# A change to a kernel

A Trainium2 kernel in Tile. Each change is traced through the code before it is run; then its result is given, and at the end why.

## The inputs

From the reference program:

~~~python
D_MODEL = 1024
BATCH = 1
SEQ = 512
DEPTH = 1
GRID_W = 64
CTX_LEN = 256
HEAD_DIM = 64
ATTN_Q_HEADS = 8
ATTN_KV_HEADS = 2
ATTN_GROUP = ATTN_Q_HEADS // ATTN_KV_HEADS
WINDOW = 128
ATTN_BLOCK = 128
ROPE_BASE = 10000.0
DN_HEADS = 8
DN_HEAD_DIM = 64
CONV_W = 3
CHUNK = 64
N_DIR = 2
D_FF = 4 * D_MODEL
EPS = 1e-6
NEG_INF = -1e30
ATTN_WIDTH = ATTN_Q_HEADS * HEAD_DIM
KV_WIDTH = ATTN_KV_HEADS * HEAD_DIM
DN_WIDTH = DN_HEADS * DN_HEAD_DIM
IN_SPLITS = (ATTN_WIDTH, KV_WIDTH, KV_WIDTH, DN_WIDTH, DN_WIDTH, DN_WIDTH, DN_WIDTH,
             N_DIR * DN_HEADS, N_DIR * DN_HEADS, D_MODEL, D_MODEL)
IN_WIDTH = 4 * DN_WIDTH + ATTN_WIDTH + 2 * KV_WIDTH + 2 * N_DIR * DN_HEADS + 2 * D_MODEL
kernel_name = "hybrid_swa_gdn_dit_layer"
_drawn_inputs = setup_inputs
def setup_inputs(seed: int = 0) -> dict:
    key = jax.random.key(seed)
    ks = jax.random.split(key, 24)
    f32 = jnp.float32
    nrm = lambda k, shape, s: jax.random.normal(k, shape, f32) * s
    dt = jnp.exp(jax.random.uniform(ks[12], (DEPTH, N_DIR, DN_HEADS), f32, np.log(1e-3), np.log(1e-1)))
    return {
        "x": nrm(ks[0], (BATCH, SEQ, D_MODEL), 1.0),
        "c": nrm(ks[1], (BATCH, D_MODEL), 1.0),
        "ctx": nrm(ks[2], (BATCH, CTX_LEN, D_MODEL), 1.0),
        "c_ctx": nrm(ks[3], (D_MODEL,), 1.0),
        "w_ada": nrm(ks[4], (DEPTH, D_MODEL, 6 * D_MODEL), 0.5 * D_MODEL ** -0.5),
        "b_ada": nrm(ks[5], (DEPTH, 6 * D_MODEL), 0.02),
        "g_norm1": 1.0 + nrm(ks[6], (DEPTH, D_MODEL), 0.1),
        "w_in": nrm(ks[7], (DEPTH, D_MODEL, IN_WIDTH), D_MODEL ** -0.5),
        "q_norm_g": 1.0 + nrm(ks[8], (DEPTH, HEAD_DIM), 0.1),
        "k_norm_g": 1.0 + nrm(ks[9], (DEPTH, HEAD_DIM), 0.1),
        "attn_sink": nrm(ks[10], (DEPTH, ATTN_Q_HEADS), 0.5),
        "conv_w": nrm(ks[11], (DEPTH, CONV_W, 3 * DN_WIDTH), CONV_W ** -0.5),
        "a_log": jnp.log(jax.random.uniform(ks[13], (DEPTH, N_DIR, DN_HEADS), f32, 1.0, 16.0)),
        "dt_bias": dt + jnp.log(-jnp.expm1(-dt)),
        "dn_norm_g": 1.0 + nrm(ks[14], (DEPTH, DN_HEAD_DIM), 0.1),
        "w_br_attn": nrm(ks[15], (DEPTH, ATTN_WIDTH, D_MODEL), ATTN_WIDTH ** -0.5),
        "w_br_dn": nrm(ks[16], (DEPTH, DN_WIDTH, D_MODEL), DN_WIDTH ** -0.5),
        "w_out": nrm(ks[17], (DEPTH, D_MODEL, D_MODEL), D_MODEL ** -0.5),
        "g_norm2": 1.0 + nrm(ks[18], (DEPTH, D_MODEL), 0.1),
        "w_mlp1": nrm(ks[19], (DEPTH, D_MODEL, D_FF), D_MODEL ** -0.5),
        "w_mlp2": nrm(ks[20], (DEPTH, D_FF, D_MODEL), D_FF ** -0.5),
    }
def setup_inputs(seed=0):
    import zlib
    import numpy as np
    out = dict(_drawn_inputs(seed))
    spreads = {}
    factors = {'ctx': 3.959,
     'g_norm1': 2.722,
     'q_norm_g': 8.0,
     'k_norm_g': 8.0,
     'attn_sink': 8.0,
     'dn_norm_g': 5.387}
    for name, (base, spread) in spreads.items():
        noise = np.random.default_rng([zlib.crc32(name.encode()), seed]).standard_normal(out[name].shape)
        drawn = base * np.exp(spread * noise) if base else spread * noise
        out[name] = __import__('jax').numpy.asarray(drawn.astype(out[name].dtype))
    for name, factor in factors.items():
        out[name] = (out[name] * factor).astype(out[name].dtype)
    return out
~~~

## The kernel

This version passes the check below. Parts that the changes do not touch are left out, as marked.

~~~python
import heapq
import numpy as np
from contextlib import ExitStack
import concourse.bass as bass
import concourse.tile as tile
from concourse import mybir
from concourse._compat import with_exitstack
F32 = mybir.dt.float32
F32R = mybir.dt.float32r
BF16 = mybir.dt.bfloat16
AF = mybir.ActivationFunctionType
ALU = mybir.AluOpType
AX = mybir.AxisListType
PSUM = bass.MemoryType.PSUM
NU = 167
NWR, NWS = 2, 3
WAHEAD = 2
LODMA = 3, 19
FILL = 144, 28, 36, (8, 7, 3)
INV = 2, 12, 18, 0
QTS = 7, 5, 4, 7, 3, 6, 10, 7
CO = 1
LEAD = 0
ATT = 32
NHALF = 3
NONES, NWAIT = 30, 8
AHEAD = 2
LATE = 3
HPAUSE = 2
FPAUSE, CPAUSE = 12, 12
NPL = ()
WEARLY = 0
SIGNAL = 120
ND1 = 3
NGD = 5
P = 128
D = 1024
KT = D // P
SEQ = 512
CTX = 256
TOK = SEQ + CTX
HD = 64
NH = 8
CH = 64
HC = CH // 2
NCC = CTX // CH
NCL = SEQ // CH
NC_ = NCC + NCL
WINDOW = 128
EPS = 1e-6
NEG = -1e30
SET_L, SET_E, SET_S = "natural_log_exp_and_others", "exp_and_others", "silu_and_others"
TABLES = {AF.Ln: [SET_L], AF.Exp: [SET_L, SET_E], AF.Tanh: [SET_E, SET_S], AF.Silu: [SET_S]}
ZP, UP = (0, 0, 1, 1), (0, 1, 0, 1)
UORD, SORD = (0, 3, 1, 2), (0, 2, 1, 3)
UPOS, SPOS = [UORD.index(q) for q in range(4)], [SORD.index(q) for q in range(4)]
T_AK, T_AV, T_AQ, T_AB = 0, 1, 2, 6
T_DK, T_DV, T_DQ, T_DZ = 7, 11, 15, 19
T_GA, T_GD = 23, 31
N_IN = 39
class Buf:
    def __init__(self, arena, start, n, ap):
        self.arena, self.start, self.n, self.ap = arena, start, n, ap
    def __getitem__(self, k):
        return self.ap[k]
    def part(self, o, cols):
        u = self.arena.unit
        return Buf(self.arena, self.start + o // u, cols // u, self.ap[:, o:o + cols])
    def free(self):
        for i in range(self.start, self.start + self.n):
            assert self.arena.used[i]
            self.arena.used[i] = False
class Arena:
    def __init__(self, at, unit, n):
        self.at, self.unit, self.used, self.ptr = at, unit, [False] * n, 0
    def get(self, cols, keep=False):
        n, tot = -(-cols // self.unit), len(self.used)
        order = range(tot - n, -1, -1) if keep else [(self.ptr + i) % tot for i in range(tot)]
        for s in order:
            if s + n <= tot and not any(self.used[s:s + n]):
                break
        else:
            raise MemoryError(f"{cols} columns, {self.used.count(False)} units free")
        self.used[s:s + n] = [True] * n
        if not keep:
            self.ptr = (s + n) % tot
        return Buf(self, s, n, self.at(s * self.unit, cols))
@with_exitstack
def tile_layer(ctx: ExitStack, tc: tile.TileContext, I: dict, out: bass.AP, dbg=None):
    nc = tc.nc
    V, A, G, PE = nc.vector, nc.scalar, nc.gpsimd, nc.tensor
    low = -(-nc._sbuf_addr_for_side("left") // 32) * 32
    base = -(-low // 1024) * 1024
    nc.alloc_sbuf_tensor("arena", [P, NU * 256 + (base - low) // 4], F32, side="left")
    wp = ctx.enter_context(tc.tile_pool(name="wp", bufs=1))
    mats = ctx.enter_context(tc.tile_pool(name="mats", bufs=1))
    const = ctx.enter_context(tc.tile_pool(name="const", bufs=1))
    sb = ctx.enter_context(tc.tile_pool(name="sb", bufs=1))
    ps = ctx.enter_context(tc.tile_pool(name="ps", bufs=1, space=PSUM))
    uid = [0]
    def nm(s):
        uid[0] += 1
        return f"{s}_{uid[0]}"
    mem = Arena(lambda o, n: nc.alloc_sbuf_tensor_at(nm("m"), [P, n], F32, offset=base + o * 4).ap(), 256, NU)
    psum = ps.tile([P, 8 * 512], F32, name="banks")
    banks = Arena(lambda o, n: psum[:, o:o + n], 512, 8)
    def small(shape, name, dt=F32, bufs=4, tag=None):
        return sb.tile(shape, dt, tag=tag or name, bufs=bufs, name=nm(name))
    alloc, bank = mem.get, lambda n=1: banks.get(n * 512)
    def cload(key, shape, pool=const):
        t = pool.tile(list(shape), F32, name=f"c_{key}")
        nc.sync.dma_start(out=t, in_=I[key])
        return t
    def dump(key, ap):
        if dbg is not None and key in dbg:
            nc.sync.dma_start(out=dbg[key], in_=ap)
    r32 = lambda ap: ap.bitcast(F32R)
    f32_ = lambda ap: ap.bitcast(F32)
    bc = lambda ap, n: ap.unsqueeze(2).broadcast_to([ap.shape[0], ap.shape[1], n])
    nosync = mybir.DependencyInfo(mybir.DependencyClass.NoSync, mybir.DependencyReason.DATA)
    actg = {"set": None, "head": None, "ops": []}
    ties = []
    def tie(later, name):
        tc.add_manual_dep(later, name, nosync, reason="order")
        ties.append((later.name, name))
    def act(out_, in_, func, **kw):
        sets = TABLES.get(func)
        if sets and actg["set"] not in sets:
            head = A.preload_act_table_set(sets[0])
            for o in actg["ops"]:
                tie(head.ins, o.name)
            actg.update(set=sets[0], head=head.ins, ops=[head.ins])
        r = A.activation(out_, in_, func, **kw)
        if sets:
            tie(r.ins, actg["head"].name)
            actg["ops"].append(r.ins)
        return r
    cc = cload("cc", [P, KT, 2])
    prm = cload("prm", [P, 188])
    ones = mats.tile([P, P], F32, name="ones")
    V.memset(ones, 1.0)
    epsc = const.tile([P, 1], F32, name="epsc")
    V.memset(epsc, EPS)
    epsc4 = const.tile([P, 1], F32, name="epsc4")
    V.memset(epsc4, 4 * EPS)
    onec = const.tile([P, 1], F32, name="onec")
# ... lines 147 to 152 left out
    qgs = const.tile([P, 1], F32, name="qgs")
# ... lines 154 to 160 left out
    nsink = const.tile([P, 8], F32, name="nsink")
    V.tensor_scalar(nsink, sink, -1.0, None, op0=ALU.mult)
    def follow(later, earlier):
        tie(later.ins, earlier.ins.name)
    def split(src, hi, lo, eng=None):
        A.activation(r32(hi), src, AF.Copy)
        (eng or V).tensor_tensor(r32(lo), src, hi, op=ALU.subtract)
    wb_ = banks.get(512, True)
    for _ in range(NONES):
        PE.matmul(wb_[:, :P], ones, ones, start=True, stop=True)
# ... lines 171 to 175 left out
    bada1 = const.tile([P, KT], F32, name="bada1")
    V.tensor_scalar(bada1, bada[:, 8:16], 1.0, None, op0=ALU.add)
    def ada(kt):
        rp_ = banks.get(512, True)
        for half in range(2):
            wb = alloc(1024)
            nc.sync.dma_start(out=wb.ap, in_=I["wada1"][kt, half])
            for g in range(4):
                last[0] = PE.matmul(rp_[32 * g:32 * g + 32, :256], scond[:, half * 4 + g], wb[:, g * 256:(g + 1) * 256],
                                    start=(half == 0), stop=(half == 1))
            wb.free()
        return rp_
    last = [None]
    xs_, cs_ = alloc(8 * SEQ), alloc(8 * CTX)
    for k2 in range(KT // 2):
        nc.sync.dma_start(out=xs_[:, k2 * 1024:(k2 + 1) * 1024], in_=I["xT"][k2])
    modA = const.tile([P, KT, 2], F32, name="modA")
    modS = const.tile([P, KT, 2], F32, name="modS")
    def columns(kt, rp_):
        rb_ = alloc(256)
        A.activation(rb_.ap, rp_[:, :256], AF.Copy)
        rp_.free()
        mp_ = banks.get(512, True)
        mp = mp_[:, 0:4].rearrange("p (h n) -> p h n", h=2)
        for half in range(2):
            last[0] = PE.matmul(mp[:, half, :], rb_[:, half * P:(half + 1) * P], prm[:, 184:186], start=True, stop=True)
        if kt == 0:
            wb_ = banks.get(512, True)
            for _ in range(NWAIT):
                PE.matmul(wb_[:, :P], ones, rb_[:, :P], start=True, stop=True)
# ... lines 206 to 211 left out
    def wload(src, n=KT, bufs=None, late=False):
        raw = wp.tile([P, KT, P], F32, tag="wr", bufs=NWR, name=nm("wr"))[:, :n]
# ... lines 214 to 216 left out
        else:
            hi, lo = (wp.tile([P, KT, P], F32, tag=t, bufs=NWS, name=nm(t))[:, :n] for t in ("wh", "wl"))
# ... lines 219 to 227 left out
    def load_early():
        bb = alloc(1024), alloc(1024)
        ebufs.extend(bb)
        early.append((wload(I["win"][list(EARLY)[len(early)]], bufs=bb), bank(2)))
    def mm3(acc, w, xs, start=True, stop=True, ks=None):
        ks = list(range(len(xs))) if ks is None else ks
        n = len(ks)
        for i, k in enumerate(ks):
            xhi, xlo = xs[i]
            PE.matmul(acc, w[0][:, k, :], xhi, start=(start and i == 0), stop=False)
            PE.matmul(acc, w[0][:, k, :], xlo, start=False, stop=False)
            r = PE.matmul(acc, w[1][:, k, :], xhi, start=False, stop=(stop and i == n - 1))
        return r
    def modulate(t, src, r, sc, sh, hi, lo, eng=V):
        V.scalar_tensor_tensor(t, src, sc, r, op0=ALU.mult, op1=ALU.mult)
        upper[0] = A.activation(r32(hi), t, AF.Identity, bias=sh)
        eng.scalar_tensor_tensor(r32(lo), t, sh, hi, op0=ALU.add, op1=ALU.subtract)
        return r32(hi), r32(lo)
    rp0 = ada(0)
# ... lines 247 to 254 left out
    def norm1(src, nt, n, r, sq_after=None):
# ... lines 256 to 270 left out
        ss = bank()
        follow(PE.matmul(ss[:, :n], ones, tot[:, :n], start=True, stop=True), last[0])
        tot.free()
        act(r, ss[:, :n], AF.Ln, bias=epsc, scale=1.0 / D)
# ... lines 275 to 278 left out
    def features(kt):
        t = alloc(768)
        o, oc = kt * 1024, kt * 512
        if len(hx) == kt:
            hx.append(modulate(t[:, :512], xt[kt], rx, modA[:, kt, 0:1], modS[:, kt, 0:1],
                               H[:, o:o + 512], H[:, o + 512:o + 1024]))
        if len(normed) == 2:
            hc.append(modulate(t[:, 512:768], ct_[kt], rc, modA[:, kt, 1:2], modS[:, kt, 1:2],
                               HCb[:, oc:oc + 256], HCb[:, oc + 256:oc + 512]))
        t.free()
    def early_x(w, acc, k):
        return mm3(acc[:, :512], w, [hx[k]], start=(k == 0), stop=(k == KT - 1), ks=[k])
    normed = [norm1(xs_, 4, SEQ, rx)]
    follow(w0, normed[0])
# ... lines 293 to 297 left out
    low0 = early_x(*early[0], 0)
    follow(low0, last[0])
    last[0] = low0
    normed.append(norm1(cs_, 2, CTX, rc, hi0))
    for kt in range(KT):
        features(kt)
        if kt + AHEAD < KT:
            columns(kt + AHEAD, ada(kt + AHEAD))
        if len(early) < len(EARLY):
            load_early()
        for (w, acc), k0 in zip(early, EARLY.values()):
            for k in range(kt + 1) if kt == k0 else (kt,):
                if k or acc is not early[0][1]:
                    early_x(w, acc, k)
                mm3(acc[:, 512:768], w, [hc[k]], start=(k == 0), stop=(k == KT - 1), ks=[k])
    for b in ebufs + [xs_, cs_, rstd, scb]:
        b.free()
    ident = cload("ident", [P, P], mats)
    bones = cload("bones", [P, P], mats)
    identb = mats.tile([P, P], BF16, name="identb")
    V.tensor_copy(identb, ident)
    maskb = mats.tile([P, 2, P], BF16, name="maskb")
# ... lines 320 to 323 left out
    cs = alloc(1024, True)
    cost, sint = cs[:, :512], cs[:, 512:]
    nc.sync.dma_start(out=cost, in_=I["cost"])
    nc.sync.dma_start(out=sint, in_=I["sint"])
    selq = cload("selq", [64, 80])
# ... lines 329 to 342 left out
    wq += [(I["wbr"][1, ct], 4) for ct in range(8)] + [(I["wout"][ct], KT) for ct in range(8)]
    wq = [lambda a=a, i=i: wload(*a, late=LODMA[0] <= i < LODMA[1]) for i, a in enumerate(wq)]
    wn = [wq.pop(0)() for _ in range(WAHEAD)]
    def wnext():
        w = wn.pop(0)
        if wq:
            wn.append(wq.pop(0)())
        return w
    def in_tile_steps(ti, with_ctx):
        for (_, e), t in zip(early, EARLY):
            if t == ti:
                return e
        w = wnext()
        acc = bank(2 if with_ctx else 1)
        for k in range(KT):
            mm3(acc[:, :512], w, hx[k:k + 1], start=(k == 0), stop=(k == KT - 1), ks=[k])
            if with_ctx:
                mm3(acc[:, 512:768], w, hc[k:k + 1], start=(k == 0), stop=(k == KT - 1), ks=[k])
            if k < KT - 1:
                yield
        return acc
    def in_tile(ti, with_ctx):
        g = in_tile_steps(ti, with_ctx)
        while True:
            try:
                next(g)
            except StopIteration as e:
                return e.value
    def qk_norm(acc, n, gain, turn=False):
        t = alloc(1024)
        raw, sq = t[:, :n], t[:, 512:512 + n]
# ... lines 374 to 377 left out
        if turn:
            rot = alloc(512)
            V.stream_shuffle(rot.ap, raw, [(i + 16) % 32 for i in range(32)])
            V.tensor_tensor(raw, raw, cost, op=ALU.mult)
            V.tensor_tensor(rot.ap, rot.ap, sint, op=ALU.mult)
            V.tensor_tensor(raw, raw, rot.ap, op=ALU.add)
# ... lines 384 to 390 left out
    Q = [b.ap.rearrange("p (b j t) -> p b j t", b=4, j=4) for b in Qb]
    KH, KLo = [alloc(768, True), alloc(768, True)], [alloc(768, True), alloc(768, True)]
    VS = alloc(1536, True)
    own = [slice(0, 64), slice(64, 128)]
    for kv in range(2):
        G.memset(KLo[kv][own[1 - kv]], 0.0)
    def k_attn():
        acc = yield from in_tile_steps(T_AK, True)
# ... lines 399 to 401 left out
        for src, o in ((t[:, :512], slice(0, 512)), (t2[:, :CTX], slice(512, 768))):
            for kv, r in enumerate(own):
                for r2 in own:
                    A.activation(r32(KH[kv][r2, o]), src[r], AF.Copy)
                V.tensor_tensor(r32(KLo[kv][r, o]), src[r], KH[kv][r, o], op=ALU.subtract)
# ... lines 407 to 409 left out
    def v_attn():
# ... lines 411 to 418 left out
        p3, v3_ = pt[:, :768].rearrange("p (b c) -> p b c", b=6), VS.ap.rearrange("p (b c) -> p b c", b=6)
        for kv, r in enumerate(own):
            o = 128 * kv
            hi, lo = v3_[:, :, o + 64 * kv:o + 64 * kv + 64], v3_[:, :, o + 64 * (1 - kv):o + 64 * (1 - kv) + 64]
# ... lines 423 to 425 left out
    def q_attn(j):
        acc = yield from in_tile_steps(T_AQ + j, False)
        t = qk_norm(acc.ap, SEQ, qgs, True)
        acc.free()
        src = t[:, :512].rearrange("p (b t) -> p b t", b=4)
        for kv, r in enumerate(own):
            split(src[r], Q[kv][r, :, j, :], Q[kv][own[1 - kv], :, j, :])
        t.free()
        yield
    pkd = {}
    def span(qb):
        b0, b1 = max(qb - 1, 0), min(qb + 1, 3)
        nb = b1 - b0 + 1
        return b0, b1, nb, nb * P + CTX
    def scores(qb, kv):
        b0, b1, nb, n = span(qb)
        nl = nb * P
        l0 = 512 - nl
        ks = slice(b0 * P, (b1 + 1) * P)
        pkd[qb, kv] = probs, pks = [], []
        st = small([P, 4, 4], "st", bufs=4)
        nsk = nsink[:, kv * 4:kv * 4 + 4]
        mask = lambda loc: ((loc[:, :P], 0, qb > 0), (loc[:, nl - P:], 1, qb < 3))
        def masked(loc):
            ms = [m for m in mask(loc) if m[2]]
            for m in ms:
                PE.matmul(m[0], identb, maskb[:, m[1], :], start=False, stop=(m is ms[-1]))
        nj = 2 if nb == 2 else 1
        for j in range(0, 4, nj):
            if nb == 2:
                s = bank(2)
                both = lambda t: r32(t.rearrange("p (s k) -> p s k", k=2 * P)[:, b0 // 2:3:2 - b0 // 2])
                for x in range(2):
                    qa, sv = r32(Q[kv][:, qb, j + x, :]), s[:, x * 512:x * 512 + 512]
                    PE.matmul(sv, qa, both(KH[kv].ap), start=True, stop=False)
                    PE.matmul(sv, qa, both(KLo[kv].ap), start=False, stop=False)
                    masked(sv[:, :nl])
                svs = s.ap.rearrange("p (h k) -> p h k", h=2)
            else:
                s = bank(2)
                qa = r32(Q[kv][:, qb, j, :])
                loc, cx = s[:, l0:512], s[:, 512:768]
                PE.matmul(loc, qa, r32(KH[kv][:, ks]), start=True, stop=False)
                PE.matmul(cx, qa, r32(KH[kv][:, 512:]), start=True, stop=False)
                PE.matmul(loc, qa, r32(KLo[kv][:, ks]), start=False, stop=False)
                PE.matmul(cx, qa, r32(KLo[kv][:, 512:]), start=False, stop=True)
                masked(loc)
                svs = s[:, l0:768].rearrange("p (h k) -> p h k", h=1)
            js = slice(j, j + nj)
            V.tensor_reduce(st[:, 0, js], svs, axis=AX.X, op=ALU.max)
            V.scalar_tensor_tensor(st[:, 1, js], st[:, 0, js], -1.0, nsk[:, js], op0=ALU.mult, op1=ALU.min)
            if j % 2 == 0:
                pks.append(alloc(2 * n))
# ... lines 479 to 492 left out
    def outputs(qb, kv):
# ... lines 494 to 496 left out
        cols = [b0 + b for b in range(nb)] + [4, 5]
        last = None
        def values():
            i0, vs, ph = last
            for x, vo in enumerate(vs):
                i = i0 + x
                v = r32(VS[:, vo * 256 + kv * P:vo * 256 + (kv + 1) * P])
                PE.matmul(pv.ap, v, r32(ph[0][:, x * 512:x * 512 + 512]), start=(i == 0), stop=False)
                PE.matmul(pv.ap, v, r32(ph[1][:, x * 512:x * 512 + 512]), start=False, stop=(i == len(cols) - 1))
            for b in ph:
                b.free()
# ... lines 508 to 540 left out
    def weave(*work):
        done = [0] * len(work)
        while True:
            left = [(d / n, i) for i, (d, (_, n)) in enumerate(zip(done, work)) if d < n]
            if not left:
                break
            i = min(left)[1]
            next(work[i][0], None)
            done[i] += 1
    def conv(y, acc, ci):
        n = y.shape[-1]
        w = [cw[:, 3 * ci + j:3 * ci + j + 1] for j in range(3)]
        A.activation(y, acc, AF.Copy, scale=w[1])
        V.scalar_tensor_tensor(y[:, 1:], acc[:, :n - 1], w[0], y[:, 1:], op0=ALU.mult, op1=ALU.add)
        V.scalar_tensor_tensor(y[:, :n - 1], acc[:, 1:], w[2], y[:, :n - 1], op0=ALU.mult, op1=ALU.add)
    def silu2(y, x):
        t = alloc(x.shape[-1])
        act(t.ap, x, AF.Tanh, scale=0.5)
        V.scalar_tensor_tensor(y, t.ap, 1.0, x, op0=ALU.add, op1=ALU.mult)
        t.free()
# ... lines 561 to 575 left out
    nega = const.tile([16, 16], F32, name="nega")[:, :1]
# ... lines 577 to 596 left out
    def kv_tile(ti, ci, dst):
        acc = in_tile(ti, True)
        conv(dst[:, :SEQ], acc[:, :512], ci)
        conv(dst[:, SEQ:TOK], acc[:, 512:768], ci)
        acc.free()
# ... lines 602 to 606 left out
    def col(c):
        return SEQ + c * CH if c < NCC else (c - NCC) * CH
    NM = NC_ * 4
# ... lines 610 to 616 left out
    gtok, btok = (const.tile([P, 2, NM], F32, name=n) for n in ("gtok", "btok"))
# ... lines 618 to 621 left out
    gsp = const.tile([P, 2, 2, NM], F32, name="gsp")
    split(gtok, gsp[:, 0], gsp[:, 1])
    eg = const.tile([P, 5, NM], F32, name="eg")
    eG, tb, tbO = eg[:, 0:2], eg[:, 2:4], eg[:, 4]
    egl = const.tile([P, 2, NM], F32, name="egl")
# ... lines 627 to 638 left out
    bO = const.tile([P, NM], F32, name="bO")
# ... lines 640 to 643 left out
    ED = [alloc(1024, True) for _ in range(2)]
    EO = alloc(1024, True)
    NTO = [alloc(512, True) for _ in range(3)]
# ... lines 647 to 667 left out
        for _ in half_products(kk, gi, kT):
# ... lines 669 to 707 left out
    def fw(src, t):
        V.transpose(mat(t), src.rearrange("p (m i) -> p i m", i=HC))
    def bw(src, t):
        V.transpose(t.rearrange("p (j i) -> p i j", i=HC), src.rearrange("p (m i) -> p i m", i=HC))
    X, X3 = [], []
    def new_x(n):
        b = alloc(1024 * n, True)
        v = b.ap.rearrange("p (n r s) -> p n r s", n=n, s=HC)
        X.append((b, v))
        X3.extend(v[:, i] for i in range(n))
# ... lines 718 to 734 left out
    def back(dst, g, swap):
        V.transpose(dst.rearrange("p m i -> p i m"), X3[g].rearrange("p r s -> p s r") if swap else X3[g])
    def combine(nto, XTf, XRf, XTb, XRb, XAf, XAb, inplace, between=lambda: None):
# ... lines 738 to 748 left out
        XO = bank()
# ... lines 750 to 769 left out
    def strided(ap, *dims):
        return bass.AP(ap.tensor, ap.offset, [list(ap.ap[0]), *map(list, dims)])
# ... lines 772 to 784 left out
    KTM, VTM = [None] * 3, [None] * 3
    qT = []
    def q_tile(q):
        acc = yield from in_tile_steps(T_DQ + q, False)
        qT.append(alloc(SEQ, True))
        conv(qT[q].ap, acc.ap, 0 + q)
        acc.free()
        yield
    def mats():
        for q in range(4):
            l2n(kT[q].ap, 1.0, ((0, SEQ), (SEQ, TOK)), epsc)
            yield
        for gi in range(3):
            yield from chunk_mats(gi)
    def attn_in():
        yield from k_attn()
        for j in range(4):
            yield from q_attn(j)
        yield from v_attn()
# ... lines 804 to 817 left out
    def v_tile(q):
        vT.append(alloc(TOK, True))
        kv_tile(T_DV + q, 8 + q, vT[q])
    pre = []
    def invert_all():
        yield from invert(X[0], lowm.ap)
        pre.append(True)
        lowm.free()
        new_x(2)
        fw(neg[1].ap, X[1][0][:, :1024])
        bw(neg[2].ap, X[1][0][:, 1024:])
        neg[1].free()
        neg[2].free()
        yield
        yield from invert(X[1])
    inv = invert_all()
    def run_inv(n):
        for _ in range(n):
            next(inv, None)
    def seq(*fs):
        for f in fs:
            f()
            yield
# ... lines 841 to 845 left out
    XA = [None, None]
    v64 = lambda ap: ap.rearrange("p (m i) -> p m i", i=CH)
    def silu_v():
        for q in range(4):
            silu2(vT[q].ap, vT[q].ap)
    def to_tokens(dst, src, g):
        dst[g] = alloc(1024, True)
        tok_major(src, dst[g], range(4 * g, 4 * g + 4), ZP if dst is VTM else UP)
# ... lines 854 to 869 left out
        for kind, i in todo:
# ... lines 871 to 889 left out
    def q_tiles():
        for q in range(4):
            yield from q_tile(q)
        for n, _ in enumerate(gate_tiles(gates[:ND1])):
            if n % 3 == 2:
                yield
# ... lines 896 to 905 left out
    for _ in qts:
# ... lines 907 to 925 left out
    modT = const.tile([P, 4, 8], F32, name="modT")
    def late_mod(grp):
        for j in range(8):
            wa = alloc(1024)
            nc.sync.dma_start(out=wa.ap, in_=I["wada2"][grp, j])
            V.scalar_tensor_tensor(wa.ap, wa.ap, 0.5, scr.ap, op0=ALU.mult, op1=ALU.mult, accum_out=modT[:, grp, j:j + 1])
            wa.free()
            if j == 7:
                V.tensor_tensor(modT[:, grp], modT[:, grp], bada[:, 16 + 8 * grp:24 + 8 * grp], op=ALU.add)
            yield
    late = (x for grp in range(4) for x in late_mod(grp))
    late_n = [0]
    def filler():
        yield from br_a()
        yield from gate_tiles(gates[ND1:12 + NGD])
    fill = filler()
    def run_late(n):
        for _ in range(n):
            if late_n[0] < 24:
                late_n[0] += 1
                next(late)
    def run_fill(n):
        for _ in range(n):
            next(fill, None)
# ... lines 950 to 954 left out
    def chain_step(d, step):
        lat = step >= NCC
        c = step if d == 0 else NC_ - 1 - (step - NCC) if lat else NCC - 1 - step
        cl = c - NCC if lat else c
        S, last = state[d], step == NC_ - 1
        m4 = slice(c * 4, c * 4 + 4)
        z = zb[d]
# ... lines 962 to 967 left out
        if S is not None:
            for x, src in enumerate((kT, qT) if lat else (kT,)):
                for q in (0, 2, 1, 3):
                    for a in range(2):
# ... lines 972 to 975 left out
            R = Rb.ap
            V.tensor_tensor(hv2(by2(R)), hv2(zt[:, :, 0:128]), bc2(eG[:, d, m4]), op=ALU.mult)
            V.scalar_tensor_tensor(R, vt, -0.5, R, op0=ALU.mult, op1=ALU.add)
        else:
            R = vt
        yield
        u = zt[:, :, 256:384]
        def place(q):
            o = 512 * (UPOS[q] // 2) + 256 + 64 * (UPOS[q] % 2)
            return slice(o, o + HD)
        for q in (0, 1, 3, 2):
            for a in range(2):
                r = r2[a ^ ZP[q]]
                PE.matmul(z[r2[a ^ UP[q]], place(q)], XA[lat][d][r, (cl * 4 + q) * CH:(cl * 4 + q + 1) * CH],
                          R[r, q * HD:(q + 1) * HD], start=True, stop=True)
        if S is not None:
            Rb.free()
        if not last:
            uk = alloc(256)
            V.tensor_tensor(hv2(by2(uk.ap)), hv2(u), bc2(tb[:, d, m4]), op=ALU.mult)
# ... lines 996 to 1002 left out
        yield
        if not last:
            sn = zt[:, :, 384:512]
            for q in range(4):
# ... lines 1007 to 1022 left out
        if lat:
# ... lines 1024 to 1037 left out
            zqb.free()
    def steps(r):
        for step in r:
            both = [chain_step(d, step) for d in range(2)]
            for _ in range(3):
                for g in both:
                    next(g, None)
                yield
    def rest():
        for q in range(4):
            l2n(qT[q].ap, HD ** -0.5, ((0, SEQ),), epsc4)
            yield
        for g in (1, 2):
            to_tokens(VTM, vT, g)
            yield
        for t in vT:
            t.free()
        for g in (1, 2):
            to_tokens(KTM, kT, g)
            yield
    to_tokens(VTM, vT, 0)
    to_tokens(KTM, kT, 0)
    weave((steps(range(NCC)), 3 * NCC), (inv, 40), (fill, FILL[0]), (rest(), 9))
    for _ in inv:
        pass
# ... lines 1063 to 1085 left out
    IA = [alloc(2048, True), alloc(2048, True)]
# ... lines 1087 to 1094 left out
        for _ in half_products(qq, 1 + g, qT):
# ... lines 1096 to 1121 left out
    ot = ot_.ap.rearrange("p (c q v) -> p c q v", c=NCL, q=4)
    for n, _ in enumerate(steps(range(NCC, NC_))):
        run_fill(FILL[3][n % 3])
        if n % 3 == 1 and n < 3 * NCL // 2:
            run_late(1)
    for _ in fill:
# ... lines 1128 to 1159 left out
    for _ in gate_tiles(gates[12 + NGD:]):
        pass
    H.free()
    Y = [alloc(1024) for _ in range(8)]
# ... lines 1164 to 1184 left out
    def residual(ct, acc, cols):
        x = xn_[ct][:, cols]
        V.scalar_tensor_tensor(x, acc.ap[:, cols], gt1h[:, ct:ct + 1], x, op0=ALU.mult, op1=ALU.add)
        sq = ssq if ct == 0 else alloc(512)
        A.activation(sq[:, cols], x, AF.Square)
        if ct:
            V.tensor_tensor(ssq[:, cols], ssq[:, cols], sq[:, cols], op=ALU.add)
            sq.free()
# ... lines 1193 to 1203 left out
    MH = [[alloc(2048, True) for _ in range(2)] for _ in range(2)]
# ... lines 1205 to 1209 left out
    wfirst = []
    ts = []
    def norm(n):
        cols = halves[n]
        ssx = bank()
        PE.matmul(ssx[:, cols], ones, ssq[:, cols], start=True, stop=True)
        act(rx[:, cols], ssx[:, cols], AF.Ln, bias=epsc, scale=1.0 / D)
        ssx.free()
        act(rx[:, cols], rx[:, cols], AF.Exp, scale=-0.5)
        ts.append(alloc(2048))
        for kt in range(KT):
            modulate(ts[-1][:, kt * 256:kt * 256 + 256], xn_[kt][:, cols], rx[:, cols], mA[:, kt:kt + 1],
                     modT[:, 1, kt:kt + 1], f32_(mh[n][kt][0]), f32_(mh[n][kt][1]))
    first = []
    def load_first():
        for i in range(NHALF):
            bufs = [alloc(1024), alloc(1024)]
            first.append([bufs, wload(I["wm1"][i], bufs=bufs)])
    if WEARLY:
        load_first()
    for n, cols in enumerate(halves):
        for i in range(NHALF):
            if n and i == NHALF - 1:
                norm(0)
            mm3(accs[i][:, cols], wlast[i], cut(ys, cols))
            residual(8 - NHALF + i, accs[i], cols)
    for b in accs:
        b.free()
    if not WEARLY:
        load_first()
    for f in first:
        f.append(bank())
    for n, cols in enumerate(halves):
        for i, (_, w, acc) in enumerate(first):
            mm3(acc[:, cols], w, mh[n])
            if n == i == 0:
# ... lines 1246 to 1250 left out
    class Pair:
        def __init__(self, f):
            self.f, self.w = f, {}
        def parts(self, src, *names):
            n = src.shape[-1]
            hi, lo = alloc(n), alloc(n)
            split(src, hi.ap, lo.ap)
            for i, w in enumerate(names):
                self.w[w] = [b.part(i * 512, 512) for b in (hi, lo)]
        def load1(self):
            raw = [alloc(1024), alloc(1024)]
            for i, r in enumerate(raw):
                nc.sync.dma_start(out=r.ap, in_=I["wm1"][self.f + i].rearrange("p k c -> p (k c)"))
            b11, b21, b12, b22 = [r.part(o, 512) for r in raw for o in (0, 512)]
# ... lines 1265 to 1271 left out
            for b in (t13, b11, b12):
                b.free()
            self.left = b21, b22, t2_
        def load2(self):
            b21, b22, t = self.left
            self.parts(b21.ap, "21")
            self.parts(b22.ap, "22")
            V.tensor_tensor(t.ap, b21.ap, t.ap, op=ALU.subtract)
            self.parts(t.ap, "T4")
            for b in self.left:
                b.free()
        def prod(self, dst, x, w):
            n = 0
            for k in range(4):
                for i, j in ((0, 0), (0, 1), (1, 0)):
                    PE.matmul(dst, r32(self.w[w][i][:, k * P:(k + 1) * P]), xs7[x][k][j], start=(n == 0), stop=(n == 11))
                    n += 1
            for b in self.w.pop(w):
                b.free()
        def first(self):
            x, y = bank(), bank()
            self.o, self.u = alloc(1024), alloc(512)
# ... lines 1294 to 1325 left out
    def combos():
        t1, t2 = ts
        sS = [alloc(1024) for _ in range(4)]
        V.tensor_tensor(sS[2].ap, t1[:, :1024], t2[:, :1024], op=ALU.subtract)
        V.tensor_tensor(sS[1].ap, t2[:, 1024:], sS[2].ap, op=ALU.subtract)
        V.tensor_tensor(sS[0].ap, t2[:, :1024], t2[:, 1024:], op=ALU.add)
        V.tensor_tensor(sS[3].ap, t1[:, 1024:], sS[1].ap, op=ALU.subtract)
        for b in ts:
            b.free()
        sh1 = small([P, 4], "sh1", bufs=1)
        sh2 = modT[:, 1]
        V.tensor_tensor(sh1, sh2[:, 0:4], sh2[:, 4:8], op=ALU.add)
        AS = [alloc(2048, True) for _ in range(4)]
# ... lines 1339 to 1355 left out
    FT = 8
    pairs = [[Pair(hf * FT + f) for f in range(0, FT, 2)] if hf else [] for hf in range(4)]
    for hf in range(4):
        act_, xs = [], []
        for f in range(0 if hf else FT):
            if first:
                bufs, _, acc = first.pop(0)
            else:
                bufs = [alloc(1024), alloc(1024)]
# ... lines 1365 to 1385 left out
        ps_ = pairs[hf]
        for i, p_ in enumerate(ps_):
            p_.first()
            if i:
                p_.load2()
            if i + 1 < len(ps_):
                p_.second()
            if i + 2 < len(ps_):
                ps_[i + 2].load1()
        ws = [w2(0), w2(1)]
        if hf:
            ps_[-1].second()
        accs = [bank(), bank()]
        ks = list(range(FT))
        for cols in (ks[:FT - 2], ks[FT - 2:]):
            for acc, w in zip(accs, ws):
                mm3(acc.ap, w, [xs[k] for k in cols], start=(cols[0] == 0), stop=(cols[-1] == FT - 1), ks=cols)
        for ct in range(8):
            if ct > 1:
                accs.append(bank())
                mm3(accs[ct].ap, w2(ct), xs)
            V.scalar_tensor_tensor(xn_[ct], accs[ct].ap, modT[:, 3, ct:ct + 1], xn_[ct], op0=ALU.mult, op1=ALU.add)
            accs[ct].free()
            if hf == 3:
                nc.sync.dma_start(out=out[ct], in_=xn_[ct])
            if hf < 3 and ct in (3, 5):
                (pairs[hf + 1][0].load1 if ct == 3 else pairs[hf + 1][0].load2)()
        for b in act_:
            b.free()
        if hf < 3:
            pairs[hf + 1][1].load1()
    return ties
class Step:
    RINGS = {"wr": NWR, "wh": NWS, "wl": NWS, "st": 4}
    def __init__(self, ins):
        self.name, self.ins, self.kind = ins.name, ins, type(ins).__name__
        self.eng = str(ins.engine).split(".")[-1]
        outs, ins_ = ([o for o in os if getattr(o, "bass_ap", None) is not None] for os in (ins.outs, ins.ins))
        self.writes, self.reads = (sorted({c for o in os for c in self.cells(o.bass_ap)}) for os in (outs, ins_))
        both = [o.bass_ap for o in outs + ins_]
        shared = [c for c in self.reads if c[0] == "bank"]
        self.writes, self.reads = self.writes + shared, [c for c in self.reads if c not in shared]
        self.tiles = {a.tensor.name: a.tensor.manual_sbuf_range for a in both}
        size = lambda a: int(np.prod([n for _, n in a.ap[1:]]))
        self.cols = max([size(a) for a in both], default=1)
        self.bytes = max([4 * a.ap[0][1] * size(a) for a in both], default=0)
        self.psum = any(o.bass_ap.tensor.name.startswith("banks") for o in ins_)
        if self.kind == "InstMatmult":
            self.tile, self.cols, self.dtype = tuple(ins.tile_size), size(outs[0].bass_ap), str(ins_[0].dtype)
    @staticmethod
    def cells(a):
        t = a.tensor
        if "DRam" in type(t).__name__:
            return []
        row = int(np.prod(list(t.shape)[1:]))
        p0, c0 = divmod(a.offset, row)
        quads = range(p0 // 32, (p0 + a.ap[0][1] - 1) // 32 + 1)
        cols = np.array([c0])
        for s, n in a.ap[1:]:
            cols = np.unique(cols[:, None] + np.arange(n) * s)
        if t.name.startswith("banks"):
            return [("bank", int(b), 0) for b in np.unique(cols // 512)]
        cols = np.unique(cols // HC) if t.manual_sbuf_range else cols
        return [(t.name, int(c), q) for c in cols for q in quads]
    def cost(self):
        n = self.cols
        if self.kind == "InstMatmult":
            if self.dtype.endswith("32r"):
                return max(60, 7 + .43 * n if n < 512 else 226), 300
            if self.dtype.endswith("16"):
                return 60, 200
            if self.tile == (P, P):
                return max(60, 110 if n <= P else 1.68 * n), 400
            return (142 if self.tile[0] == P else 42 if self.tile[1] > HC else 20), 250
        if self.kind == "InstStreamTranspose":
            return 2010, 2100
        if self.eng == "DVE":
            own = 67 + 1.04 * n + 60 * self.psum if n > 8 else 100
            return own, own + 85
        if self.eng == "Activation":
            own = 1290 if "Load" in self.kind else max(195, 36 + .893 * n) + 20 * self.psum
            return own, own + 130
        return 550, 560
def needs(steps, ties):
    at = {s.name: k for k, s in enumerate(steps)}
    before = [set() for _ in steps]
    for later, name in ties:
        before[at[later]].add(at[name])
    users, rings = {}, {tag: [] for tag in Step.RINGS}
    for k, s in enumerate(steps):
        for t in s.tiles:
            tag = t.split("_")[0]
            if tag in rings:
                if t not in users:
                    rings[tag].append(t)
                users.setdefault(t, []).append(k)
    for tag, ts in rings.items():
        for old, new in zip(ts, ts[Step.RINGS[tag]:]):
            before[users[new][0]].update(users[old])
    places = {}
    for k, s in enumerate(steps):
        for t, place in s.tiles.items():
            if place:
                places.setdefault(t, (place, []))[1].append(k)
    for n, (place, ks) in enumerate(list(places.values())):
        gate = len(before)
        before.append(set())
        for (lo, hi), old in list(places.values())[:n]:
            if lo < place[1] and place[0] < hi:
                before[gate].update(k for k in old if k < ks[0])
                for o in (o for o in old if o > ks[0]):
                    before[o].update(k for k in ks if k < o)
                    for k in (k for k in ks if k > o):
                        before[k].add(o)
        for k in ks:
            before[k].add(gate)
    wrote, read = {}, {}
    for k, s in enumerate(steps):
        for c in s.reads:
            if c in wrote:
                before[k].add(wrote[c])
        for c in s.writes:
            before[k].update(read.pop(c, ()))
            if c in wrote:
                before[k].add(wrote[c])
            wrote[c] = k
        for c in s.reads:
            read.setdefault(c, []).append(k)
        before[k].discard(k)
    return before
def arrange(tc, nc, ties):
    steps = [Step(i) for i in nc.cur_bb.bb.instructions if "Boundary" not in type(i).__name__]
    before = needs(steps, ties)
    after, left, ready = [[] for _ in before], [len(b) for b in before], [0.] * len(before)
    for k, b in enumerate(before):
        for p in b:
            after[p].append(k)
    engines = {"PE", "DVE", "Activation", "Pool", "SP"}
    free, links = dict.fromkeys(engines, 0.), {"SP": 0., "Pool": 0.}
    coming, here, last = {e: [] for e in engines}, {e: [] for e in engines}, {}
    def release(ns, at_):
        for n in ns:
            ready[n] = max(ready[n], at_(n))
            left[n] -= 1
            if not left[n]:
                if n < len(steps):
                    heapq.heappush(coming[steps[n].eng], (ready[n], n))
                else:
                    release(after[n], lambda _: ready[n])
    first = [n for n, b in enumerate(before) if not b]
    for n in first:
        left[n] = 1
    release(first, lambda _: 0.)
    order = mybir.DependencyInfo(mybir.DependencyClass.NoSync, mybir.DependencyReason.DATA)
    for _ in steps:
        t, e = min((free[e] if here[e] else max(free[e], coming[e][0][0]), e) for e in engines if here[e] or coming[e])
        while coming[e] and coming[e][0][0] <= t:
            heapq.heappush(here[e], heapq.heappop(coming[e])[1])
        k = heapq.heappop(here[e])
        s = steps[k]
        if "DMA" in s.kind:
            rate, lag = (400., 1000) if e == "SP" else (159., 900)
            links[e] = max(t + lag, links[e]) + s.bytes / rate
            own, end = (350 if e == "SP" else 900), links[e] + 1300
        else:
            own, end = s.cost()
            end += t
        free[e] = t + own
        own_ = "DMA" not in s.kind
        def seen(n):
            same = own_ and n < len(steps) and steps[n].eng == e
            return free[e] if same and e == "PE" else end + 20 if same else end + SIGNAL
        release(after[k], seen)
        if e in last:
            tc.add_manual_dep(s.ins, last[e], order, reason="order")
        last[e] = s.name
def _constants():
    c = {}
    i = np.arange(P)
    c["ident"] = np.eye(P, dtype=np.float32)
    c["bones"] = (i[:, None] // 64 == i[None] // 64).astype(np.float32)
    m = np.zeros((P, 2, P), np.float32)
    m[:, 0] = np.where(i[None] >= i[:, None], 0.0, NEG)
    m[:, 1] = np.where(i[None] <= i[:, None], 0.0, NEG)
    c["masks"] = m.reshape(P, 256)
    nf = HD // 4
    fr = (np.float32(10000.0) ** (-np.arange(nf, dtype=np.float32) / np.float32(nf))).astype(np.float32)
    t = np.arange(SEQ)
    pos = np.stack([t // 64, t % 64]).astype(np.float32)
    f = np.arange(HD)
    ang = pos[f // 32][:, :] * fr[f % 16][:, None]
    sgn = np.where(f % 32 < 16, -1.0, 1.0)[:, None]
    c["cost"] = np.tile(np.cos(ang).astype(np.float32), (2, 1))
    c["sint"] = np.tile((np.sin(ang) * sgn).astype(np.float32), (2, 1))
    l, j = i[:, None], i[None]
    blk, half = l // CH == j // CH, l // HC == j // HC
    first = lambda v: v % CH < HC
    tri = np.zeros((P, 10, P), np.float32)
    for n, cond in enumerate((half & (l > j), half & (l < j), blk & (l <= j), blk & (l >= j), blk & (l > j), blk & (l < j),
                              half & (l > j) & first(j), half & (l < j) & ~first(j),
                              blk & first(j) & ~first(l), blk & ~first(j) & first(l))):
        tri[:, n] = cond
    c["tri"] = tri.reshape(P, 1280)
    l, j = (i % HC)[:, None], np.arange(HC)[None]
    c["mi"] = np.stack([l <= j, l >= j], 1).astype(np.float32)
    c["nmask"] = -np.stack([j >= l, j <= l], 1).astype(np.float32)
    r = np.arange(HC)
    c["lowm"] = np.tile((r[:, None] > r[None]).astype(np.float32).reshape(1, -1), (P, 1))
    return c
def pack(i):
    def blk(w):
        k, n = w.shape
        return np.ascontiguousarray(w.reshape(k // P, P, n // P, P).transpose(2, 1, 0, 3))
    cols = lambda v: v.reshape(-1, P).T
    a = {}
    x, c_, cx, cn = i["x"][0], i["c"][0], i["ctx"][0], i["c_ctx"]
    a["xT"] = np.ascontiguousarray(x.T.reshape(4, 2, P, SEQ).transpose(0, 2, 1, 3).reshape(4, P, 1024))
    a["ctxT"] = np.ascontiguousarray(cx.T.reshape(2, 4, P, CTX).transpose(0, 2, 1, 3).reshape(2, P, 1024))
    a["cc"] = np.ascontiguousarray(np.stack([cols(c_), cols(cn)], -1))
    wa = i["w_ada"][0]
    ka = wa.reshape(KT, P, 6, KT, P)
# ... lines 1607 to 1630 left out
    prm[:, 64] = np.tile(i["q_norm_g"][0], 2)
    prm[:, 65] = np.tile(i["k_norm_g"][0], 2)
    prm[:, 66] = np.tile(i["dn_norm_g"][0], 2)
# ... lines 1634 to 1637 left out
    sel = np.zeros((64, 2, 5, 4, 2), np.float32)
    for n, (kind, places, order) in enumerate(((0, ZP, range(4)), (1, ZP, range(4)), (0, UP, UORD), (1, UP, UORD), (0, (0,) * 4, range(4)))):
        for h in range(2):
            for x, q in enumerate(order):
                for d in range(2):
                    sel[kind * 32 + d * 8 + 2 * q + (h ^ places[q]), h, n, x, d] = 1.0
    a["selq"] = sel.reshape(64, 80)
    prm[:, 145] = -1.0 * (np.arange(P) % CH < HC)
# ... lines 1646 to 1650 left out
def kernel(**inputs):
    import concourse.bacc as bacc
    from concourse.bass_utils import run_bass_kernel_spmd
    arrays = pack({k: np.asarray(v) for k, v in inputs.items()})
    nc = bacc.Bacc("TRN2", target_bir_lowering=False, num_devices=1)
    aps = {k: nc.dram_tensor(f"in_{k}", v.shape, mybir.dt.from_np(v.dtype), kind="ExternalInput").ap()
           for k, v in arrays.items()}
    out = nc.dram_tensor("out_0", (KT, P, SEQ), F32, kind="ExternalOutput").ap()
# ... lines 1659 to 1664 left out
~~~

## The check

Each version is built for the chip and then run in the instruction-level simulator with its race detector on. The run must end, and the outputs must be finite and agree with the reference within bounds. A version can fail by a data race, a semaphore race, a deadlock, NaN or inf, wrong values, a read of memory that it has not written, or a refusal by the build. The simulator fills memory that was never written with NaN and refuses most reads of bytes that still belong to an earlier tile. Tile gives a tile its slot at its first write; tiles of one tag take their slots in the order in which the code first writes them, while other ready work may be reordered; a deadlock over slots is found when the kernel is built.

## Change 1, to the kernel above

~~~diff
--- before.py
+++ after.py
@@ -30,7 +30,7 @@
 FPAUSE, CPAUSE = 12, 12
 NPL = ()
 WEARLY = 0
-SIGNAL = 120
+STICK = 50
 ND1 = 3
 NGD = 5
 P = 128
@@ -1430,8 +1430,11 @@
         self.cols = max([size(a) for a in both], default=1)
         self.bytes = max([4 * a.ap[0][1] * size(a) for a in both], default=0)
         self.psum = any(o.bass_ap.tensor.name.startswith("banks") for o in ins_)
-        if self.kind == "InstMatmult":
+        self.dma = "DMA" in self.kind
+        self.whole = self.kind != "InstMatmult"
+        if not self.whole:
             self.tile, self.cols, self.dtype = tuple(ins.tile_size), size(outs[0].bass_ap), str(ins_[0].dtype)
+            self.whole = self.tile == (P, P)
     @staticmethod
     def cells(a):
         t = a.tensor
@@ -1451,14 +1454,14 @@
         n = self.cols
         if self.kind == "InstMatmult":
             if self.dtype.endswith("32r"):
-                return max(60, 7 + .43 * n if n < 512 else 226), 300
+                return (226 if n == 512 else max(60, 7 + .44 * n)), n * .44 + 175
             if self.dtype.endswith("16"):
-                return 60, 200
-            if self.tile == (P, P):
-                return max(60, 110 if n <= P else 1.68 * n), 400
-            return (142 if self.tile[0] == P else 42 if self.tile[1] > HC else 20), 250
+                return 96, 240
+            if self.whole:
+                return (110, 280) if self.ins.is_transpose else (max(62, 1.72 * n), max(62, 1.72 * n) + 170)
+            return (142, 300) if self.tile[0] == P else (30 if self.tile[1] > HC else 19, 220)
         if self.kind == "InstStreamTranspose":
-            return 2010, 2100
+            return 1950, 2090
         if self.eng == "DVE":
             own = 67 + 1.04 * n + 60 * self.psum if n > 8 else 100
             return own, own + 85
@@ -1513,52 +1516,89 @@
             read.setdefault(c, []).append(k)
         before[k].discard(k)
     return before
+SEEN = {"PE": 54, "DVE": 34, "Activation": 37, "Pool": 60, "SP": 60}
 def arrange(tc, nc, ties):
     steps = [Step(i) for i in nc.cur_bb.bb.instructions if "Boundary" not in type(i).__name__]
     before = needs(steps, ties)
+    order = mybir.DependencyInfo(mybir.DependencyClass.NoSync, mybir.DependencyReason.DATA)
+    last = {}
+    for k in listed(steps, before):
+        s = steps[k]
+        if s.eng in last:
+            tc.add_manual_dep(s.ins, last[s.eng], order, reason="order")
+        last[s.eng] = s.name
+def listed(steps, before, stick=STICK):
+    n = len(steps)
     after, left, ready = [[] for _ in before], [len(b) for b in before], [0.] * len(before)
     for k, b in enumerate(before):
         for p in b:
             after[p].append(k)
-    engines = {"PE", "DVE", "Activation", "Pool", "SP"}
-    free, links = dict.fromkeys(engines, 0.), {"SP": 0., "Pool": 0.}
-    coming, here, last = {e: [] for e in engines}, {e: [] for e in engines}, {}
-    def release(ns, at_):
-        for n in ns:
-            ready[n] = max(ready[n], at_(n))
-            left[n] -= 1
-            if not left[n]:
-                if n < len(steps):
-                    heapq.heappush(coming[steps[n].eng], (ready[n], n))
+    engines = ("PE", "DVE", "Activation", "Pool", "SP")
+    free, links = dict.fromkeys(engines, 0.), {"SP": 3200., "Pool": 0.}
+    free["SP"] = 750.
+    coming, here, out = {e: [] for e in engines}, {e: [] for e in engines}, []
+    flight, whole, cold = [], True, False
+    words, asked = 0, {n: 0. for n in range(3)}
+    def release(ks, at_):
+        for k in ks:
+            ready[k] = max(ready[k], at_(k))
+            left[k] -= 1
+            if not left[k]:
+                if k < n:
+                    heapq.heappush(coming[steps[k].eng], (ready[k], k))
                 else:
-                    release(after[n], lambda _: ready[n])
-    first = [n for n, b in enumerate(before) if not b]
-    for n in first:
-        left[n] = 1
+                    release(after[k], lambda _: ready[k])
+    first = [k for k, b in enumerate(before) if not b]
+    for k in first:
+        left[k] = 1
     release(first, lambda _: 0.)
-    order = mybir.DependencyInfo(mybir.DependencyClass.NoSync, mybir.DependencyReason.DATA)
     for _ in steps:
         t, e = min((free[e] if here[e] else max(free[e], coming[e][0][0]), e) for e in engines if here[e] or coming[e])
         while coming[e] and coming[e][0][0] <= t:
             heapq.heappush(here[e], heapq.heappop(coming[e])[1])
-        k = heapq.heappop(here[e])
+        k = here[e][0]
+        if e == "PE":
+            same = min((x for x in here[e] if steps[x].whole == whole), default=k)
+            if same <= k + stick:
+                k = same
+        here[e].remove(k)
+        heapq.heapify(here[e])
         s = steps[k]
-        if "DMA" in s.kind:
-            rate, lag = (400., 1000) if e == "SP" else (159., 900)
-            links[e] = max(t + lag, links[e]) + s.bytes / rate
-            own, end = (350 if e == "SP" else 900), links[e] + 1300
+        out.append(k)
+        if s.dma and e == "SP":
+            if len(flight) >= 8:
+                t = max(t, flight[-8])
+            links[e] = end = max(t + (2400 if s.bytes > 100000 else 1600), links[e]) + s.bytes / 422
+            flight.append(end)
+            own = 400
+        elif s.dma:
+            links[e] = end = max(t + 2400, links[e]) + s.bytes / 159
+            own = 900
         else:
-            own, end = s.cost()
-            end += t
+            own, lag = s.cost()
+            if e == "PE":
+                one = s.dtype.endswith("32r") or s.dtype.endswith("16") or s.ins.is_transpose
+                words, had = words + (2 if one else 4), words
+                block = int(words / 256 + .55)
+                if block > int(had / 256 + .55):
+                    asked[block] = t + 2350 + min(3000, max(0, links["SP"] - t - 1500))
+                t = max(t, asked.get(int(had / 256 - .6), 0))
+                if s.whole != whole:
+                    t += 92 if whole else 130
+                    cold = whole = s.whole
+                elif cold and whole and s.dtype.endswith("32r"):
+                    t, cold = t + 100, False
+            end = t + lag
         free[e] = t + own
-        own_ = "DMA" not in s.kind
-        def seen(n):
-            same = own_ and n < len(steps) and steps[n].eng == e
-            return free[e] if same and e == "PE" else end + 20 if same else end + SIGNAL
+        def seen(x):
+            if x >= n:
+                return end + 40
+            f = steps[x].eng
+            if not s.dma and f == e:
+                return free[e] if e == "PE" else end + 10
+            return end + SEEN[f]
         release(after[k], seen)
-        if e in last:
-            tc.add_manual_dep(s.ins, last[e], order, reason="order")
-        last[e] = s.name
+    return out
 def _constants():
     c = {}
     i = np.arange(P)
~~~

### Trace

1. The diff, hunk by hunk.
 - Constants: `SIGNAL = 120` is removed and `STICK = 50` is added. No buffer is touched.
 - `Step.__init__`: adds `self.dma` and `self.whole`. For a matmul, `whole` is `self.tile == (P, P)`.
 - `Step.cost`: new numbers, and a read of `self.ins.is_transpose`.
 - `SEEN` and a short `arrange`: the list now comes from `listed`, and the NoSync edges per engine are added over it.
 - `listed`: start times for SP, a model of DMAs in flight, a model of instruction fetch, penalties for tile-mode switches, and a PE pick that prefers the current mode within 50 positions.
 No shape, bank index, slot count, pool tag or operand in `tile_layer` changes.

2. What reaches the machine? Only `tc.add_manual_dep(s.ins, last[s.eng], order, ...)` does. It makes one chain per engine, as the old loop did, so cost numbers act only through the order. Semaphores are generated by Tile. The question becomes whether every possible result of `listed` is a legal order.

3. Is the output a linear extension of `before`? `left[k] = len(b)` counts predecessors, and `release` decrements once for each. A step enters `coming` only at `not left[k]`. Steps with no predecessors get `left[k] = 1` and one release, reaching 0. The pick is always from `here[e]`, which holds released steps only. `release(after[k], seen)` runs once per popped step, after `out.append(k)`. Each predecessor therefore precedes its successor in `out`, whatever the times are.

4. Gates: indices from `n` up are the nodes added by `needs`. For these, `k < n` is false and `release(after[k], lambda _: ready[k])` runs at once inside the same call, so `k` is still the gate. `seen(x)` returns `end + 40` for `x >= n` before `steps[x]` is indexed, so no index goes out of range. `n` in `listed` is `len(steps)`, and nothing rebinds it there: `release` and the loop over `first` now use `k`.

5. The new PE pick, first trip: `whole` is True, `here["PE"]` holds the first warm-up matmul, and `same` equals `k`. Middle trip: if `here` is [900, 930, 960], with 900 a small tile and 930 and 960 whole, and `whole` is True, then `same = 930`, and 930 <= 950 selects it. With [900, 960] the test 960 <= 950 fails and 900 is taken. If nothing matches, `default=k` returns the head. `here[e].remove(k)` removes one unique integer and `heapify` restores the heap. Last trip: one element, removed, leaving an empty list. No step can be lost or emitted twice.

6. Can the pick find an empty list? When `here[e]` is empty, `t = max(free[e], coming[e][0][0])`, so the push loop moves at least one. Later increases of `t` (such as the `flight[-8]` wait, `asked`, 92 or 130) come after the pick and only make times later, `free[e]` among them. `flight[-8]` is read only with at least 8 entries. Each loop trip handles one step, and since `before` is acyclic and unchanged, some engine always has a candidate.

7. Python names and types: `asked` has keys 0 to 2, and later reads use `.get(..., 0)`. `int(0/256 - .6)` is 0. `cold = whole = s.whole` assigns both locals. `return (142, 300) if ... else (30 if ... else 19, 220)` gives a pair in both arms. The 32r line also gives a pair. `SEEN` covers five engines. `links` has SP and Pool only, as before, and the printed DMAs use `nc.sync`. The printed code no longer reads `SIGNAL`.

8. `s.dtype` is read for every non-DMA PE step, though it is set only for `InstMatmult`. Does PE carry another kind? The printed PE calls are `PE.matmul`, and `transpose` on the PE is a matmul by the Trainium skill's tensor engine page. fp32 and fp32r matmuls load their own weights. `is_transpose` as an attribute of that instruction cannot be settled from the printed lines; nothing shows it absent.

9. Data order under the new pick: could a small-tile matmul be overtaken by one that shares its bank? `cells` returns `("bank", b, 0)` for each PSUM operand, and `shared` bank reads are moved into `writes`. The line `before[k].add(wrote[c])` then chains all accesses to a bank in code order. A 50-position jump crosses only steps on other banks. Accumulation groups keep their `start` and `stop` order, so has_written behaviour per bank and the sums stay the same. This closes on the chain.

10. SBUF reuse in the arena: tensors made by `alloc_sbuf_tensor_at` overlap by address. In `needs`, the gate collects old users of any overlapping `(lo, hi)`, and each new user waits for the gate. The earlier tensor's later users are ordered in both directions. A read of another buffer's bytes would need an order outside `before`, which step 3 excludes.

11. Activation tables: each load is tied after all steps of the previous set, and each table function after its load. Both are in `ties`, hence in `before`. The ACT reordering from the new costs cannot put an `Exp` under the wrong set.

12. Rings "wr", "wh", "wl", "st": `before[users[new][0]].update(users[old])` makes tile i+3 of "wh" wait for users of tile i. Can tile i+4 be first written before tile i+3? That would need tile i+1's last matmul to be issued ahead of tile i's. The rings carry no direct edge between consecutive first writes, so a Tile slot cycle is conceivable. For "wr", two slots, the users are the DMA and whatever `wload` does, whose lines are partly left out. For "wh", the matmuls are all whole tiles, and among equal modes the smallest ready index wins, so the new preference does not itself reverse two ready weight tiles. A reversal needs the earlier one stalled on its bank or input. That stays possible but unshown.

13. Does dropping a wait on `SIGNAL` remove any synchronisation? It was only a time added in `seen`; the Trainium skill's semaphore facts are not involved, since Tile emits the waits from data accesses.

14. Weighing: the change produces another linear extension of the same constraint graph, with unchanged arithmetic and storage. The riskiest new behaviour is the PE jump of up to 50 positions. The bank chain in `needs` and the `left` counts close it for data. What remains is a ring first-write reversal giving a deadlock at build, and the unproven attribute `is_transpose`. The forecast is a pass, with deadlock as the leading alternative.

Verdict before the run: it passes the check (chance of passing: 88 in 100).

### Result

The version deadlocked.

~~~text
DeadlockException: Deadlock detected!
  line 1699, in kernel: with tile.TileContext(nc) as tc:
~~~

## Trying a fix

Step 12 found the likely fault: the DeadlockException leaves `with tile.TileContext(nc) as tc:`, line 1699, where slots are assigned. `needs` orders a ring's reuse at distance 2, 3 or 4, never neighbouring first writes, so the new times in `listed` can chain them reversed against Tile's order.

~~~diff
--- before.py
+++ after.py
@@ -1484,4 +1484,6 @@
                 users.setdefault(t, []).append(k)
     for tag, ts in rings.items():
+        for old, new in zip(ts, ts[1:]):
+            before[users[new][0]].add(users[old][0])
         for old, new in zip(ts, ts[Step.RINGS[tag]:]):
             before[users[new][0]].update(users[old])
~~~

Each tile of "wr", "wh", "wl" and "st" now gets its first step after its predecessor's, so no engine chain can demand slots in reverse. The edges follow code order, hence likely add no cycle, and no storage changes. The remaining risk is a ring in a left-out line, or a Tile dependency that `cells` does not model, giving another deadlock. Chance of passing: 77 in 100.

The patched version passed the check.

The pass confirms that ordering neighbouring first uses lets the build finish; it names no tag or pair that met the deadlock, and the patched version was not run on a chip. The patch cures the fault for the check. The order that it adds between first uses is the one that Tile keeps anyway. One loop adds the edges for all four rings, and the rings were not tested apart. The lines of `wload` that first write the weight tiles are left out, so the printed code does not show which ring was reversed.

## Why change 1 failed

The deciding rule is in the check's text: tiles of one tag are first written in the order in which the code writes them. A list that extends `before` can still break it. With `"wh": NWS`, tile 3 waits for tile 0 and tile 4 for tile 1, and the ring leaves tiles 3 and 4 unordered.

If the list puts tile 4's first writer ahead of tile 3's on one engine, `tc.add_manual_dep(s.ins, last[s.eng], ...)` pins that order. Tile holds tile 4 until tile 3 is first written, and the chain holds tile 3's writer behind tile 4's: a cycle.

Before the change no edge protected these lines either; only the order that the old costs and pick gave did.

On a chip. The build stops while the instructions are being ordered, so no program exists and nothing reaches a chip.

The trace in hindsight. Step 12 reached the place and left it open, setting the slot cycle aside as "possible but unshown". It argued about whole-tile PE matmuls, which read the ring tiles, while the rule concerns first writes; and "the smallest ready index wins" holds only among steps already ready, as its own remark on a stalled earlier tile admits. It also never tried "st", first written by `V.tensor_reduce(st[:, 0, js], ...)` on the Vector queue. Its sentence that a reversal "would need tile i+1's last matmul to be issued ahead of tile i's" is false: a first writer also waits for its own inputs, so tile i+3's can become ready after tile i+4's although the matmuls ran in code order, and tiles within the first `NWS` have no ring predecessor at all.

Step 2 asked whether every result is a legal order, and step 3 answered only that it extends `before`. Step 14 named the reversal as what remained, yet the forecast was a pass. Printed `needs` beside the rule in the check's text showed that nothing in the ring code keeps first writes in code order. The patched version adds that order and passes.

To carry over. When a change re-times a hand-made instruction order that is pinned with manual edges, check that the constraint graph, or the order that comes out of it, keeps the first writes of each tag's tiles in code order, as well as slot reuse. A valid extension of an incomplete graph proves nothing about slots.
